# A change to a kernel

A Trainium2 kernel in Tile for eight cores. Each change is traced through the code before it is run; then its result is given, and at the end why.

## The inputs

From the reference program:

~~~python
D_MODEL = 2048
BATCH = 1
SEQ = 256
DEPTH = 2
CHUNK = 64
EPS = 1e-6
N_EVEN = (DEPTH + 1) // 2
N_ODD = DEPTH // 2
GMLP_BLOCK = 128
A_HEADS = 8
A_HEAD_DIM = D_MODEL // 2 // A_HEADS
D_A = A_HEADS * A_HEAD_DIM
POOL_WINDOWS = (2, 4, 8, 16)
B_GROUPS = len(POOL_WINDOWS)
B_GROUP_DIM = D_MODEL // 2 // B_GROUPS
D_B = B_GROUPS * B_GROUP_DIM
C_HEADS = 16
Q_LORA = 512
KV_LORA = 512
NOPE_DIM = 128
ROPE_DIM = 64
V_DIM = 128
ROPE_THETA = 10000.0
Q_BLOCK = 128
D_FF = -(-8 * D_MODEL // (3 * 256)) * 256
kernel_name = "hybrid_gmlp_pool_mla_stream_trunk"
_drawn_inputs = setup_float32
def setup_float32(seed: int = 0) -> dict:
    key = jax.random.key(0)
    ks = jax.random.split(key, 24)
    f32 = jnp.float32
    def w(k, shape, fan_in):
        return jax.random.normal(k, shape, f32) * (fan_in ** -0.5)
    def gain(k, shape):
        return 1.0 + 0.05 * jax.random.normal(k, shape, f32)
    return {
        'x': jax.random.normal(ks[0], (BATCH, SEQ, D_MODEL), f32),
        'g_mix': gain(ks[1], (DEPTH, D_MODEL)),
        'g_ffn': gain(ks[2], (DEPTH, D_MODEL)),
        'g_final': gain(ks[3], (D_MODEL,)),
        'w_in_ab': w(ks[4], (N_EVEN, D_MODEL, 2 * D_A + D_B), D_MODEL),
        'g_v': gain(ks[5], (N_EVEN, D_A)),
        'w_s': w(ks[6], (N_EVEN, A_HEADS, GMLP_BLOCK, GMLP_BLOCK), GMLP_BLOCK),
        'b_s': 1.0 + 0.1 * jax.random.normal(ks[7], (N_EVEN, A_HEADS, GMLP_BLOCK), f32),
        'w_pool': w(ks[8], (N_EVEN, B_GROUPS, B_GROUP_DIM, B_GROUP_DIM), B_GROUP_DIM),
        'pool_scale': 1.0 + 0.1 * jax.random.normal(ks[9], (N_EVEN, D_B), f32),
        'w_out_ab': w(ks[10], (N_EVEN, D_A + D_B, D_MODEL), D_A + D_B),
        'w_in_c': w(ks[11], (N_ODD, D_MODEL, Q_LORA + KV_LORA + ROPE_DIM), D_MODEL),
        'g_cq': gain(ks[12], (N_ODD, Q_LORA)),
        'g_ckv': gain(ks[13], (N_ODD, KV_LORA)),
        'w_uq': w(ks[14], (N_ODD, Q_LORA, C_HEADS * (NOPE_DIM + ROPE_DIM)), Q_LORA),
        'w_ukv': w(ks[15], (N_ODD, KV_LORA, C_HEADS * (NOPE_DIM + V_DIM)), KV_LORA),
        'w_out_c': w(ks[16], (N_ODD, C_HEADS * V_DIM, D_MODEL), C_HEADS * V_DIM),
        'w_gate': w(ks[17], (DEPTH, D_MODEL, D_FF), D_MODEL),
        'w_up': w(ks[18], (DEPTH, D_MODEL, D_FF), D_MODEL),
        'w_down': w(ks[19], (DEPTH, D_FF, D_MODEL), D_FF),
    }
def setup_float32(seed=0):
    import zlib
    import numpy as np
    out = dict(_drawn_inputs(seed))
    spreads = {}
    factors = {'g_v': 3.106, 'g_cq': 8.0, 'g_ckv': 6.845}
    for name, (base, spread) in spreads.items():
        noise = np.random.default_rng([zlib.crc32(name.encode()), seed]).standard_normal(out[name].shape)
        drawn = base * np.exp(spread * noise) if base else spread * noise
        out[name] = __import__('jax').numpy.asarray(drawn.astype(out[name].dtype))
    for name, factor in factors.items():
        out[name] = (out[name] * factor).astype(out[name].dtype)
    return out
def setup_inputs():
    return {k: jnp.asarray(v).astype(jnp.bfloat16) for k, v in setup_float32(0).items()}
~~~

## The kernel

This version passes the check below.

~~~python
import numpy as np
from contextlib import ExitStack
from concourse import mybir
import concourse.bass as bass
from concourse.libnrt import PhysicalAddress, get_dma_mask_from_physical, logical_to_physical_core_id
BF = mybir.dt.bfloat16
HF = mybir.dt.float16
F32 = mybir.dt.float32
ALU = mybir.AluOpType
ACTF = mybir.ActivationFunctionType
AX = mybir.AxisListType
BACKLOG = 2.6
NSEM = 37
A8 = ("core_a", "core_b", "hbm")
GROUPS = [list(range(8))]
EPS = 1e-6
WINDOWS = (2, 4, 8, 16)
def input_shard_spec():
    return {
        "g_ffn": (None, A8),
        "g_final": (A8,),
        "g_v": (None, A8),
        "w_s": (None, A8, None, None),
        "b_s": (None, A8, None),
        "w_pool": (None, ("core_a", "core_b"), None, "hbm"),
        "pool_scale": (None, A8),
        "w_out_ab": (None, None, A8),
        "w_uq": (None, None, A8),
        "w_ukv": (None, None, A8),
        "w_out_c": (None, None, A8),
        "w_gate": (None, None, A8),
        "w_up": (None, None, A8),
    }
def band_table():
    t = np.arange(256)
    out = np.zeros((4, 128, 384), np.float16)
    for g, win in enumerate(WINDOWS):
        b = np.zeros((256, 256), np.float32)
        for tt in t:
            cnt = min(tt + 1, win)
            b[max(0, tt - win + 1):tt + 1, tt] = 1.0 / cnt
            b[tt, tt] -= 1.0
        out[g, :, 0:256] = b[0:128, :]
        out[g, :, 256:384] = b[128:256, 128:256]
    return out
def rope_table():
    pos = np.arange(256, dtype=np.float32)
    inv = (10000.0 ** (-np.arange(0, 64, 2, dtype=np.float32) / 64)).astype(np.float32)
    ang = inv[:, None] * pos[None, :]
    c, s = np.cos(ang), np.sin(ang)
    cos = np.concatenate([c, c, c, c], 0)
    sin = np.concatenate([-s, s, -s, s], 0)
    key = np.stack([np.concatenate([c, c], 0).T.reshape(2, 128, 64), np.concatenate([-s, s], 0).T.reshape(2, 128, 64)], 2)
    key = key.transpose(1, 0, 2, 3).reshape(128, 256)
    return np.concatenate([cos, sin, key], 1).astype(np.float32)
def kernel(tc, ins, outs):
    nc = tc.nc
    out = outs[0]
    ET = mybir.EngineType
    es = ExitStack()
    with es:
        W = es.enter_context(tc.sbuf_pool(name="w", bufs=1))
        C = es.enter_context(tc.sbuf_pool(name="c", bufs=1))
        T = es.enter_context(tc.sbuf_pool(name="t", bufs=2))
        P = es.enter_context(tc.psum_pool(name="p", bufs=1))
        es.enter_context(tc.manual_schedule(engines={ET.PE, ET.SP, ET.Pool, ET.DVE, ET.Activation}))
        band_d = nc.inline_tensor(band_table().reshape(4 * 128, 384), name="bandtab")
        rope_d = nc.inline_tensor(rope_table(), name="ropetab")
        eye_d = nc.inline_tensor(np.eye(128, dtype=np.float32), name="eyetab")
        def gup(nm, dt=F32):
            return P.tile([128, 512 if dt == F32 else 1024], dt, name=nm, tag="gu", bufs=6)
        def sm(nm, dt=F32):
            return P.tile([128, 512 if dt == F32 else 1024], dt, name=nm, tag="sm", bufs=2)
        SYNC = mybir.DependencyInfo(mybir.DependencyClass.Sync, mybir.DependencyReason.DATA)
        queue = []
        def ld(o, i, cost, limit=BACKLOG, after=None):
            d = nc.sync.dma_start(out=o, in_=i)
            if after is not None:
                tc.add_manual_dep(d.ins, after.ins.name, SYNC)
            queue.append((d, cost))
            total = 0.0
            for prev, c in reversed(queue):
                total += c
                if total > limit:
                    if prev is not d:
                        tc.add_manual_dep(d.ins, prev.ins.name, SYNC)
                    break
            return d
        w8 = W.tile([128, 16, 256], BF, name="xinw", tag="w_oc")
        xtw = W.tile([128, 2, 16, 128], HF, name="xtw", tag="wd0")
        xt = [xtw[:, b] for b in range(2)]
        xin = w8[:].rearrange("p k n -> p (k n)").rearrange("p (b f) -> p b f", b=2)
        eye = C.tile([128, 128], F32, name="eye")
        eyeb = C.tile([128, 128], BF, name="eyeb")
        gm = C.tile([16, 128], BF, name="gm")
        gr = C.tile([16, 128], BF, name="gr")
        gf = C.tile([128, 32], F32, name="gf")
        nc.sync.dma_start(out=eye[:], in_=eye_d[:, :])
        nc.scalar.dma_start(out=gm[:], in_=ins["g_mix"][0].rearrange("(j p) -> j p", p=128))
        ld(xin[:, 0, :], ins["x"][0, 0:128, :], 1.45, 99)
        nc.scalar.dma_start(out=xin[:, 1, :], in_=ins["x"][0, 128:256, :])
        pid = nc.sync.partition_id()
        G_MIX1, G_FFN, G_V, G_POOL, G_C = 16, 18, 22, 23, 24
        s1 = W.tile([128, 24 * 512], BF, name="s1", tag="s1")
        w_in = s1[:, 0:8192].rearrange("p (k n) -> p k n", k=16)
        w_oab = s1[:, 8192:12288].rearrange("p (k n) -> p k n", k=16)
        winab = ins["w_in_ab"][0].rearrange("(k p) n -> p k n", p=128)
        for kk in range(0, 16, 8):
            ld(w_in[:, kk:kk + 8, 256:384], winab[:, kk:kk + 8, bass.ds(1024 + pid * 128, 128)], 1.46, 99)
        ws_in = C.tile([128, 128], BF, name="ws_in")
        band = C.tile([128, 384], HF, name="band")
        wp = C.tile([128, 2, 128], BF, name="wp")
        bsb = C.tile([128, 128], BF, name="bsb")
        xown = C.tile([128, 2, 256], BF, name="xown")
        small = [
            lambda: nc.sync.dma_start(out=ws_in[:], in_=ins["w_s"][0, 0]),
            lambda: nc.sync.dma_start(out=band[:], in_=band_d[bass.ds((pid // 2) * 128, 128), :]),
            lambda: nc.sync.dma_start(out=wp[:], in_=ins["w_pool"][0, 0].rearrange("(k p) n -> p k n", p=128)),
            lambda: nc.sync.dma_start(out=gr[0:2, :], in_=ins["g_mix"][1, bass.ds(pid * 256, 256)].rearrange("(j p) -> j p", p=128)),
        ]
        for kk in range(0, 16, 8):
            ld(w_in[:, kk:kk + 8, 0:256], winab[:, kk:kk + 8, bass.ds(2048 + (pid // 2) * 256, 256)], 1.57, 5.0)
            small[kk // 4]()
            small[kk // 4 + 1]()
        ld(w_in[:, 0:8, 384:512], winab[:, 0:8, bass.ds(pid * 128, 128)], 1.46, 5.0)
        nc.sync.dma_start(out=bsb[:], in_=ins["b_s"][0, 0:1, :].to_broadcast([128, 128]))
        ld(w_in[:, 8:16, 384:512], winab[:, 8:16, bass.ds(pid * 128, 128)], 1.46, 5.0)
        ld(xown[:], ins["x"][0, :, bass.ds(pid * 256, 256)].rearrange("(b p) f -> p b f", p=128), 0.3)
        oab4 = ins["w_out_ab"][0].rearrange("(k p) n -> p k n", p=128)
        for kk in (8, 12, 0, 4):
            ld(w_oab[:, kk:kk + 4, :], oab4[:, kk:kk + 4, :], 0.8, 5.0)
        def load_gu(layer, after=None):
            wg = W.tile([128, 16, 704], BF, name=f"wg{layer}", tag="wg")
            wu = W.tile([128, 16, 704], BF, name=f"wu{layer}", tag="wu")
            g4 = ins["w_gate"][layer].rearrange("(k p) n -> p k n", p=128)
            u4 = ins["w_up"][layer].rearrange("(k p) n -> p k n", p=128)
            for kt in range(16):
                limit = BACKLOG if kt > 6 else 2.2 if layer == 0 else 1.2
                ld(wg[:, kt, :], g4[:, kt, :], 0.55, limit, after=after if layer == 1 and kt == 5 else None)
                ld(wu[:, kt, :], u4[:, kt, :], 0.55, limit)
            return wg, wu
        def load_wd(layer, wd):
            src = ins["w_down"][layer].rearrange("(r f) n -> r f n", r=8)[:, :, bass.ds(pid * 256, 256)]
            for i in range(5):
                for h in range(2):
                    r = 2 * i + h
                    ld(wd[:, 4 + 8 * i + 4 * h:8 + 8 * i + 4 * h, :], src[4 * h:4 * h + 4, 128 * i:128 * i + 128, :].rearrange("r p n -> p r n"), 0.8)
                    if r < 8:
                        ld(wd[16 * r:16 * r + 16, 0:4, :], src[r, 640:704, :].rearrange("(p q) n -> p q n", q=4), 0.1)
        zero = C.tile([128, 256], BF, name="zero")
        nc.vector.memset(zero[:], 0.0)
        wcount = [0]
        def warm(n):
            wcount[0] += 1
            pw = sm(f"warm{wcount[0]}")
            for i in range(n):
                nc.tensor.matmul(pw[:, 0:256], zero[:, 0:128], zero[:], start=i == 0, stop=i == n - 1, skip_group_check=True)
        warm(16)
        nc.scalar.preload_act_table(ACTF.Gelu_apprx_tanh)
        nc.vector.tensor_copy(eyeb[:], eye[:])
        pgr = sm("pgr", BF)
        nc.tensor.transpose(pgr[:, 0:16], gm[:], eyeb[0:16, 0:16])
        nc.vector.tensor_copy(gf[:, 0:16], pgr[:, 0:16])
        stats = []
        for i in range(2):
            st = C.tile([128, 2, 128], F32, name=f"stat{i}")
            nc.gpsimd.memset(st[:], 0.0)
            if i == 0:
                nc.gpsimd.memset(st[32:33], 1.0)
            stats.append(st)
        qr = [C.tile([128, 256], HF, name=f"qr{h}") for h in range(2)]
        for h in range(2):
            nc.gpsimd.memset(qr[h][:], 0.0)
        xa = [C.tile([128, 16, 128], HF, name=f"xa{b}") for b in range(2)]
        xb = [C.tile([128, 16, 128], HF, name=f"xb{b}", tag=f"xb{b}") for b in range(2)]
        act = [[C.tile([128, 8, 2, 128], HF, name=f"act{b}{i}") for i in range(2)] for b in range(2)]
        act4 = C.tile([128, 8, 256], HF, name="act4")
        at = C.tile([128, 4, 256], HF, name="at_tail")
        a8 = act[0][0][:].rearrange("p r j t -> p r (j t)")
        y8 = act[0][1][:].rearrange("p r j t -> p r (j t)")
        ob8 = act[1]
        cbuf = [act4[:, :, b * 128:b * 128 + 128] for b in range(2)]
        vst = C.tile([128, 8, 2], F32, name="vst")
        fst = [C.tile([128, 8, 1], F32, name=f"fst{b}") for b in range(2)]
        BK = lambda b: slice(b * 128, b * 128 + 128)
        cur = {}
        def open_cc(n, shared):
            cm = tc.collective(replica_groups=GROUPS, shared_outs=shared, sems=n)
            cur["cm"] = cm
            cur["cc"] = cm.__enter__()
            cur["i"] = 0
        def close_cc():
            cur["cm"].__exit__(None, None, None)
        open_cc(NSEM, [t[:] for t in (*xa, *xb, at, *act[0], *act[1], act4, vst, *fst, stats[0], stats[1])])
        nc.gpsimd.dma_start(out=gr[2:6, :], in_=ins["g_ffn"][:, :].rearrange("l (j p) -> (l j) p", p=128))
        nc.gpsimd.dma_start(out=gr[6:7, :], in_=ins["g_v"][:, :])
        nc.gpsimd.dma_start(out=gr[7:8, :], in_=ins["pool_scale"][:, :])
        nc.gpsimd.dma_start(out=gr[8:12, :], in_=ins["g_cq"][0].rearrange("(k p) -> k p", p=128))
        nc.gpsimd.dma_start(out=gr[12:16, :], in_=ins["g_ckv"][0].rearrange("(k p) -> k p", p=128))
        epst = C.tile([128, 1], F32, name="epst")
        nc.gpsimd.memset(epst[:], EPS)
        onesf = C.tile([128, 128], F32, name="onesf")
        nc.gpsimd.memset(onesf[:], 1.0)
        onesb = C.tile([128, 128], BF, name="onesb")
        nc.gpsimd.memset(onesb[:], 1.0)
        onesD = C.tile([128, 1], F32, name="onesD")
        nc.gpsimd.memset(onesD[:], 1.0 / 2048)
        SM2 = 192.0
        ind = C.tile([128, 130], F32, name="ind")
        nc.gpsimd.memset(ind[:], 0.0)
        nc.gpsimd.memset(ind[0:16, 1:130], 1.0 / 512)
        nc.gpsimd.memset(ind[0:12, 1:130], 0.0)
        nc.gpsimd.memset(ind[0:12, 0:1], SM2 / 512)
        nc.gpsimd.memset(ind[0:8, 1:130], EPS / 2048)
        nc.gpsimd.memset(ind[0:8, 0:1], EPS * SM2 / 2048)
        nc.gpsimd.memset(ind[32:33, 1:130], EPS * EPS)
        nc.gpsimd.memset(ind[32:33, 0:1], EPS * EPS * SM2)
        ind8 = C.tile([128, 1], F32, name="ind8")
        nc.gpsimd.memset(ind8[:], 0.0)
        nc.gpsimd.memset(ind8[0:8, :], 1.0 / 2048)
        negt = C.tile([128, 64], BF, name="negt")
        nc.gpsimd.memset(negt[:], 0.0)
        nc.gpsimd.memset(negt[0:1, :], -1.0e30)
        indm = C.tile([128, 128], BF, name="indm")
        nc.gpsimd.memset(indm[:], 0.0)
        nc.gpsimd.memset(indm[0:1, 0:64], 1.0)
        def ag(dst, src, pat="R p f -> S p R f", **kw):
            cc = cur["cc"]
            s = cc.sems[cur["i"]]
            cur["i"] += 1
            n = cc.remote_dma_broadcast_einops(dst, src, remote_sem=s, repeat=pat, **kw)
            cc.wait_inc(s, n, acquire=[dst])
        STAT = "R p f -> S (R p) f"
        def mm(o, l, r, st, sp):
            nc.tensor.matmul(o, l, r, start=st, stop=sp, skip_group_check=True)
        newton = [0]
        def rsqrt_dve(o, ms, n, scale=1.0):
            newton[0] += 1
            xx = C.tile([128, n], F32, name=f"nwx{newton[0]}", tag=f"nwx{n}", bufs=2)
            ii = C.tile([128, n], mybir.dt.int32, name=f"nwi{newton[0]}", tag=f"nwi{n}", bufs=2)
            yy = C.tile([128, n], F32, name=f"nwy{newton[0]}", tag=f"nwy{n}", bufs=2)
            nc.vector.tensor_scalar(xx[:], ms, scale, EPS, ALU.mult, ALU.add)
            nc.vector.tensor_single_scalar(ii[:], xx[:].bitcast(mybir.dt.int32), 1, op=ALU.logical_shift_right)
            nc.vector.tensor_scalar(o.bitcast(mybir.dt.int32), ii[:], -1.0, float(0x5f1ffff9), ALU.mult, ALU.add)
            for c0, c1 in ((0.703952253, 0.703952253 * 2.38924456), (0.5, 1.5)):
                nc.vector.tensor_mul(yy[:], o, o)
                nc.vector.scalar_tensor_tensor(yy[:], yy[:], -c0, xx[:], ALU.mult, ALU.mult)
                nc.vector.scalar_tensor_tensor(o, yy[:], c1, o, ALU.add, ALU.mult)
        def rsqrt_ln(o, ms, bias=None):
            nc.scalar.activation(o, ms, ACTF.Ln, bias=epst[:, 0:1] if bias is None else bias)
            nc.scalar.activation(o, o, ACTF.Exp, scale=-0.5)
        def send_stat(sqs, stat, b, nm, row0=0):
            ps = sm("ss_" + nm)
            for j, s in enumerate(sqs):
                mm(ps[:, 0:128], onesb[:], s, j == 0, j == len(sqs) - 1)
            row = T.tile([1, 128], F32, name="row_" + nm, tag="row")
            nc.vector.tensor_copy(row[:], ps[0:1, 0:128])
            ag(stat[row0:row0 + 8, b, :], row[:], STAT)
        def diag_row(cols, nm):
            n = len(cols)
            pr = sm("row_" + nm)
            for b, col in enumerate(cols):
                dg = T.tile([128, 128], F32, name=f"dg_{nm}{b}", tag="dg", bufs=2)
                nc.vector.tensor_scalar_mul(dg[:], eye[:], col)
                mm(pr[:, BK(b)], onesf[:], dg[:], b == 0, b == n - 1)
            rs = C.tile([128, n * 128], F32, name="rsr_" + nm, tag=f"rsr{n}", bufs=4 // n)
            nc.scalar.copy(rs[:], pr[:, 0:n * 128])
            return rs
        def stat_col(stat, b, nm):
            ps = sm("col_" + nm)
            mm(ps[:, 0:1], stat[:, b, :], onesD[:], True, True)
            rc = C.tile([128, 1], F32, name="rc_" + nm)
            return ps, rc
        xss = C.tile([128, 2], F32, name="xss")
        sqx = W.tile([128, 2048], BF, name="sqx", tag="wmix")
        for b in range(2):
            if b == 0:
                nc.scalar.activation(sqx[:], xin[:, b, :], ACTF.Square, accum_out=xss[:, b:b + 1])
            for q in range(2):
                ptx = gup(f"ptx{b}{q}", BF)
                for k in range(8):
                    kt = 8 * q + k
                    nc.tensor.transpose(ptx[:, BK(k)], xin[:, b, kt * 128:kt * 128 + 128], eyeb[:])
                if b == 1 and q == 1:
                    for k in range(4, 8):
                        nc.scalar.activation(xt[b][:, 8 + k, :], ptx[:, BK(k)], ACTF.Copy, scale=gf[:, 8 + k:9 + k])
                for k in range(0, 4 if b == 1 and q == 1 else 8, 4):
                    kt = 8 * q + k
                    nc.vector.tensor_mul(xt[b][:, kt:kt + 4, :], ptx[:, k * 128:k * 128 + 512].rearrange("p (k t) -> p k t", k=4), gf[:, kt:kt + 4].unsqueeze(2).to_broadcast([128, 4, 128]))
        nc.scalar.activation(sqx[:], xin[:, 1, :], ACTF.Square, accum_out=xss[:, 1:2])
        rsc = C.tile([128, 2], F32, name="rsc")
        rsqrt_dve(rsc[:], xss[:], 2, 1.0 / 2048)
        pv_ = gup("pvv")
        for b in range(2):
            for kt in range(16):
                mm(pv_[:, BK(b)], xt[b][:, kt, :], w_in[:, kt, 256:384], b == 0 and kt == 0, kt == 15)
        vt = C.tile([128, 2, 128], F32, name="vt", tag="sB")
        vh_ = C.tile([128, 2, 128], HF, name="vh_")
        vss = C.tile([128, 2], F32, name="vss")
        vsq = C.tile([128, 2, 128], F32, name="vsq", tag="sE")
        for b in range(2):
            nc.scalar.activation(vt[:, b, :], pv_[:, BK(b)], ACTF.Gelu_apprx_tanh, scale=rsc[:, b:b + 1])
            nc.scalar.activation(vsq[:, b, :], vt[:, b, :], ACTF.Square, accum_out=vss[:, b:b + 1])
        ag(vst[:], vss[:])
        pws = sm("wst", BF)
        nc.tensor.transpose(pws[:, 0:128], ws_in[:], eyeb[:])
        wst = C.tile([128, 128], BF, name="wst")
        nc.vector.tensor_copy(wst[:], pws[:, 0:128])
        nc.vector.memset(wst[64:128, 0:64], 0.0)
        pz = [gup(f"pz{b}") for b in range(2)]
        zt = C.tile([128, 2, 256], HF, name="zt", tag="sG")
        for b in range(2):
            for kt in range(16):
                mm(pz[b][:, 0:256], xt[b][:, kt, :], w_in[:, kt, 0:256], kt == 0, kt == 15)
            if b == 0:
                rsr = diag_row([rsc[:, 0:1], rsc[:, 1:2]], "0")
            nc.vector.tensor_scalar_mul(zt[:, b, :], pz[b][:, 0:256], rsc[:, b:b + 1])
        vs2 = C.tile([128, 2], F32, name="vs2")
        rsv = C.tile([128, 2], F32, name="rsv")
        nc.vector.reduce_sum(vs2[:], vst[:].rearrange("p r b -> p b r"), axis=AX.X)
        rsqrt_dve(rsv[:], vs2[:], 2, 1.0 / 1024)
        pgr2 = sm("pgr2", BF)
        nc.tensor.transpose(pgr2[:, 0:16], gr[:], eyeb[0:16, 0:16])
        nc.scalar.copy(gf[:, 16:32], pgr2[:, 0:16])
        pu = gup("pu")
        def umm(k0):
            for b in range(2):
                for kt in range(k0, k0 + 8):
                    mm(pu[:, BK(b)], w_in[:, kt, 384:512], xt[b][:, kt, :], b == 0 and kt == 0, kt == 15)
        umm(0)
        pd = [gup(f"pd{c}") for c in range(2)]
        dt_ = C.tile([128, 2, 256], HF, name="dt", tag="sH")
        for c in range(2):
            mm(pd[c][:, 0:256], zt[:, 0, c * 128:c * 128 + 128], band[:, 0:256], True, False)
            mm(pd[c][:, 128:256], zt[:, 1, c * 128:c * 128 + 128], band[:, 256:384], False, True)
        nc.scalar.copy(dt_[:, 0, :], pd[0][:, 0:256])
        nc.scalar.copy(dt_[:, 1, :], pd[1][:, 0:256])
        umm(8)
        py = gup("py")
        for c in range(2):
            mm(py[:, 0:256], wp[:, c, :], dt_[:, c, :], c == 0, c == 1)
        for b in range(2):
            nc.vector.tensor_scalar_mul(vh_[:, b, :], vt[:, b, :], rsv[:, b:b + 1])
        yt = T.tile([128, 256], HF, name="yt", tag="ob")
        nc.vector.tensor_scalar_mul(yt[:], py[:, 0:256], gf[:, G_POOL:G_POOL + 1])
        ag(y8, yt[:])
        y_sent = cur["cc"].last_trigger
        u1 = C.tile([128, 256], F32, name="u1", tag="sC")
        ut = C.tile([128, 256], F32, name="ut", tag="sD")
        nc.vector.tensor_mul(u1[:], pu[:, 0:256], rsr[:])
        nc.scalar.activation(ut[:], u1[:], ACTF.Gelu_apprx_tanh)
        nc.scalar.preload_act_table(ACTF.Silu)
        pmix = gup("pmix")
        for b in range(2):
            mm(pmix[:, BK(b)], vh_[:, b, :], wst[:], b == 0, True)
        mg = C.tile([128, 2, 128], F32, name="mg", tag="sE")
        atile = T.tile([128, 256], HF, name="atile", tag="ob")
        nc.vector.scalar_tensor_tensor(mg[:], pmix[:, 0:256].rearrange("p (b t) -> p b t", b=2), gf[:, G_V:G_V + 1], bsb[:].unsqueeze(1).to_broadcast([128, 2, 128]), ALU.mult, ALU.add)
        nc.vector.tensor_mul(atile[:], mg[:].rearrange("p b t -> p (b t)"), ut[:])
        ag(a8, atile[:])
        ptr = sm("xtr", BF)
        res = C.tile([128, 2, 256], F32, name="res0", tag="res", bufs=2)
        resg = C.tile([128, 2, 256], F32, name="resg0", tag="resg", bufs=2)
        for j in range(2):
            for b in range(2):
                nc.tensor.transpose(ptr[:, j * 256 + b * 128:j * 256 + b * 128 + 128], xown[:, b, j * 128:j * 128 + 128], eyeb[:])
        nc.scalar.copy(res[:].rearrange("p j t -> p (j t)"), ptr[:, 0:512])
        for j in range(2):
            nc.gpsimd.tensor_scalar_mul(resg[:, j, :], res[:, j, :], gf[:, G_FFN + j:G_FFN + j + 1])
        wg0, wu0 = load_gu(0, y_sent)
        wd0 = W.tile([128, 6, 2048], BF, name="wd0", tag="wd0")
        for i in range(6):
            n = 128 if i < 5 else 64
            for h in range(2):
                ld(wd0[0:n, i, 1024 * h:1024 * h + 1024], ins["w_down"][0, bass.ds(pid * 704 + 128 * i, n), 1024 * h:1024 * h + 1024], 0.8 if i < 5 else 0.4)
        w_c = W.tile([128, 16, 128], BF, name="w_c")
        w_kr = W.tile([128, 16, 64], BF, name="w_kr")
        winc = ins["w_in_c"][0].rearrange("(k p) n -> p k n", p=128)
        for kk in range(0, 16, 4):
            ld(w_c[:, kk:kk + 4, :], winc[:, kk:kk + 4, bass.ds(pid * 128, 128)], 0.75)
            ld(w_kr[:, kk:kk + 4, :], winc[:, kk:kk + 4, 1024:1088], 0.4)
        w_uq = W.tile([128, 4, 384], BF, name="w_uq")
        for kk in range(0, 4, 2):
            ld(w_uq[:, kk:kk + 2, :], ins["w_uq"][0].rearrange("(k p) n -> p k n", p=128)[:, kk:kk + 2, :], 0.6)
        w_ukv = W.tile([128, 4, 512], BF, name="w_ukv")
        for kk in range(0, 4, 2):
            ld(w_ukv[:, kk:kk + 2, :], ins["w_ukv"][0].rearrange("(k p) n -> p k n", p=128)[:, kk:kk + 2, :], 0.8)
        ropet = C.tile([128, 2, 256], F32, name="ropet")
        ropek = C.tile([128, 2, 2, 64], F32, name="ropek")
        gfin = C.tile([128, 256], BF, name="gfin")
        ld(ropek[:].rearrange("p b a d -> p (b a d)"), rope_d[:, 512:768], 0.4)
        ld(ropet[:].rearrange("p a t -> p (a t)"), rope_d[:, 0:512], 0.8)
        ld(gfin[:], ins["g_final"][:].unsqueeze(0).to_broadcast([128, 256]), 0.2)
        state = {"res": res, "resg": resg}
        def project(late, early, gcol, gnext, dst, nm, mid=None):
            pm = [gup(f"pm{nm}{b}") for b in range(2)]
            res_o, resg_o = state["res"], state["resg"]
            res_n = C.tile([128, 2, 256], F32, name="res" + nm, tag="res", bufs=2)
            resg_n = C.tile([128, 2, 256], F32, name="resg" + nm, tag="resg", bufs=2)
            for b in range(2):
                for n, (w, r) in enumerate(early):
                    for j in range(2):
                        mm(pm[b][:, BK(j)], w[:, BK(j)], r(b), n == 0 and j == 0, False)
            sqs = []
            for b in range(2):
                for n, (w, r) in enumerate(late(b)):
                    if b == 1 and n == 20 and mid is not None:
                        mid(sqs)
                    for j in range(2):
                        mm(pm[b][:, BK(j)], w[:, BK(j)], r(b), n == 0 and j == 0 and not early, n == len(late(b)) - 1)
                pj = pm[b][:, 0:256].rearrange("p (j t) -> p j t", j=2)
                xg = T.tile([128, 2, 128], HF, name=f"xg_{nm}{b}", tag="xg")
                for j in range(2):
                    nc.vector.scalar_tensor_tensor(xg[:, j, :], pj[:, j, :], gf[:, gcol + j:gcol + j + 1], resg_o[:, j, BK(b)], ALU.mult, ALU.add)
                ag(dst[b][:].rearrange("p (r j) t -> p r (j t)", j=2), xg[:].rearrange("p j t -> p (j t)"))
                nc.vector.tensor_add(res_n[:, :, BK(b)], pj, res_o[:, :, BK(b)])
                sq = T.tile([128, 2, 128], BF, name=f"sq_{nm}{b}", tag="sq", bufs=4)
                nc.scalar.activation(sq[:], res_n[:, :, BK(b)], ACTF.Square)
                sqs.append([sq[:, j, :] for j in range(2)])
            def lazy():
                for j in range(2):
                    nc.gpsimd.tensor_scalar_mul(resg_n[:, j, :], res_n[:, j, :], gf[:, gnext + j:gnext + j + 1])
            state["res"], state["resg"], state["lazy"] = res_n, resg_n, lazy
            return sqs
        warm(10)
        sq1 = project(lambda b: [(w_oab[:, r, :], lambda b, r=r: a8[:, r, BK(b)]) for r in range(8)],
                      [(w_oab[:, 8 + r, :], lambda b, r=r: y8[:, r, BK(b)]) for r in range(8)], G_FFN, G_MIX1, xb, "1")
        SPLIT = 10
        acts = {}
        tail_act = C.tile([128, 2, 2, 128], HF, name="tail_act")
        nc.gpsimd.memset(tail_act[64:128, 0], 0.0)
        nc.gpsimd.memset(wd0[64:128, 5, :], 0.0)
        def ffn_up(layer, wg, wu, x2, sqs, stat, nm):
            wmix = W.tile([128, 16, 128], BF, name=f"wmix{layer}", tag="wmix")
            ps = [[gup(f"pg{nm}{b}{i}") for i in range(3)] if b == 0 or layer == 0 else None for b in range(2)]
            def mixcopy(k0, k1):
                nc.vector.tensor_copy(wmix[:, k0:k1, 0:64], wg[:, k0:k1, 640:704])
                nc.vector.tensor_copy(wmix[:, k0:k1, 64:128], wu[:, k0:k1, 640:704])
            def pairmm(b, i, kt):
                o = (i % 2) * 256
                p = ps[b][i // 2]
                x = x2[b][:, kt, :]
                mm(p[:, o:o + 128], wg[:, kt, i * 128:i * 128 + 128], x, kt == 0 and i % 2 == 0, kt == 15)
                mm(p[:, o + 128:o + 256], wu[:, kt, i * 128:i * 128 + 128], x, False, kt == 15)
            def mixmm(b, kt):
                mm(ps[b][2][:, 256:384], wmix[:, kt, :], x2[b][:, kt, :], False, kt == 15)
            def bank(b, i):
                for kt in range(SPLIT, 16):
                    pairmm(b, 2 * i, kt)
                    if i < 2:
                        pairmm(b, 2 * i + 1, kt)
                    else:
                        mixmm(b, kt)
            def finish(b, i, rs):
                p = ps[b][i][:].rearrange("p (a t) -> p a t", a=4)
                tg = T.tile([128, 2, 2, 128], HF, name=f"tg{nm}{b}{i}", tag="tg", bufs=2)
                nc.vector.tensor_mul(tg[:].rearrange("p i g t -> p (i g) t"), p, rs[:].unsqueeze(1).to_broadcast([128, 4, 128]))
                sg = T.tile([128, 2, 128], HF, name=f"sg{nm}{b}{i}", tag="sg", bufs=2)
                nc.scalar.activation(sg[:], tg[:, :, 0, :], ACTF.Silu)
                ta = T.tile([128, 2, 128], HF, name=f"a{nm}{b}{i}", tag="a", bufs=5)
                nc.vector.tensor_mul(ta[:], sg[:], tg[:, :, 1, :])
                out_in = (act[b][i][:].rearrange("p r i t -> p r (i t)"), ta[:].rearrange("p i t -> p (i t)"))
                if layer == 0:
                    acts[b, i] = ta
                else:
                    ag(*out_in)
            def finish_last(rss):
                tm = T.tile([128, 2, 3, 128], HF, name=f"tm{nm}", tag="tm", bufs=1)
                for b in range(2):
                    p = ps[b][2][:, 0:384].rearrange("p (a t) -> p a t", a=3)
                    nc.vector.tensor_mul(tm[:, b], p, rss[b][:].unsqueeze(1).to_broadcast([128, 3, 128]))
                sg = T.tile([128, 2, 128], HF, name=f"sgl{nm}", tag="sg", bufs=2)
                nc.scalar.activation(sg[:], tm[:, :, 0, :], ACTF.Silu)
                ta = T.tile([128, 2, 128], HF, name=f"al{nm}", tag="a", bufs=5)
                nc.vector.tensor_mul(ta[:], sg[:], tm[:, :, 1, :])
                if layer == 0:
                    acts["4"] = ta
                else:
                    ag(act4[:], ta[:].rearrange("p b t -> p (b t)"))
                uu = T.tile([64, 2, 128], HF, name=f"uu{nm}", tag="uu", bufs=1)
                nc.scalar.copy(uu[:], tm[64:128, :, 2, :])
                sgt = T.tile([64, 2, 128], HF, name=f"sgt{nm}", tag="sgt", bufs=1)
                nc.scalar.activation(sgt[:], tm[0:64, :, 2, :], ACTF.Silu)
                tt = tail_act[:, layer] if layer == 0 else tail_act[0:64, layer]
                nc.vector.tensor_mul(tail_act[0:64, layer], sgt[:], uu[:])
                if layer == 0:
                    acts["5"] = tt
                else:
                    ag(at[:], tt.rearrange("p b t -> p (b t)"), "R (p q) f -> S (R p) q f", sizes={"q": 4})
            cols, rss = [], []
            warm(12 if layer == 0 else 10)
            def some(b, k0, k1):
                for kt in range(k0, k1):
                    for i in range(5):
                        pairmm(b, i, kt)
            def norm(b):
                pcol, rc = stat_col(stat, b, f"{nm}{b}")
                if layer == 0:
                    rsqrt_dve(rc[:], pcol[:, 0:1], 1)
                else:
                    rsqrt_ln(rc[:], pcol[:, 0:1])
                cols.append(rc[:])
            if layer == 0:
                some(0, 0, 3)
                send_stat(sqs[0], stat, 0, f"{nm}0")
                some(0, 3, 4)
                some(1, 0, 1)
                send_stat(sqs[1], stat, 1, f"{nm}1")
                state["lazy"]()
                some(1, 1, 4)
                some(0, 4, 7)
                norm(0)
                some(1, 4, 7)
                norm(1)
                some(0, 7, SPLIT)
                rss = [diag_row([c], f"{nm}{n}") for n, c in enumerate(cols)]
                some(1, 7, SPLIT)
            else:
                send_stat(sqs[0], stat, 0, f"{nm}0")
                some(0, 0, 4)
                out_step(1)
                ps[1] = [gup(f"pg{nm}1{i}") for i in range(3)]
                some(0, 4, 7)
                send_stat(sqs[1], stat, 1, f"{nm}1")
                norm(0)
                some(0, 7, SPLIT)
                some(1, 0, 4)
                norm(1)
                some(1, 4, 7)
                rss = [diag_row([c], f"{nm}{n}") for n, c in enumerate(cols)]
                some(1, 7, SPLIT)
            mixcopy(0, SPLIT)
            for b in range(2):
                for kt in range(SPLIT):
                    mixmm(b, kt)
            mixcopy(SPLIT, 16)
            for b, i in ((0, 0), (0, 1), (0, 2), (1, 2), (1, 0), (1, 1)):
                bank(b, i)
                if i < 2:
                    finish(b, i, rss[b])
                elif b == 1:
                    finish_last(rss)
        ffn_up(0, wg0, wu0, xb, sq1, stats[1], "f0")
        nc.scalar.preload_act_table_set("natural_log_exp_and_others")
        def act_tiles(b):
            p01 = [(4 + 8 * (2 * i + e) + r, act[b][i][:, r, e, :]) for i in range(2) for r in range(8) for e in range(2)]
            p4 = [(36 + r, act4[:, r, BK(b)]) for r in range(8)] + [(q, at[:, q, BK(b)]) for q in range(4)]
            return p01 + p4 if b == 0 else p4 + p01
        gsel = C.tile([128, 1], F32, name="gsel")
        vpid = nc.vector.partition_id()
        nc.vector.tensor_copy(gsel[:], gf[:, bass.ds(vpid + G_C, 1)])
        eyeh = C.tile([128, 128], HF, name="eyeh")
        nc.vector.tensor_copy(eyeh[:], eye[:])
        halves = [[act[b][i][:].rearrange("p r j t -> p (r j t)").rearrange("p (j r t) -> p j r t", j=2, r=8) for i in range(2)] for b in range(2)]
        res_o, resg_o = state["res"], state["resg"]
        res_n = C.tile([128, 2, 256], F32, name="res2", tag="res", bufs=2)
        resg_n = C.tile([128, 2, 256], F32, name="resg2", tag="resg", bufs=2)
        sq2 = []
        def partials(b, g):
            j, q = g // 2, 4 * (g % 2)
            recv, send = halves[b]
            p = gup(f"dn{b}{g}")
            for c in range(4):
                f0 = (q + c) * 256 + j * 128
                for k in range(6):
                    r = acts[b, k // 2][:, k % 2, :] if k < 4 else acts[str(k)][:, b, :]
                    mm(p[:, BK(c)], wd0[:, k, f0:f0 + 128], r, c == 0 and k == 0, k == 5)
            dst = send[:, j, q:q + 4, :].rearrange("p r t -> p (r t)")
            if g % 2:
                h = p[:].rearrange("p (r t) -> p r t", r=4)
                nc.vector.tensor_copy(send[:, j, q:q + 2, :], h[:, 0:2])
                nc.scalar.copy(send[:, j, q + 2:q + 4, :], h[:, 2:4])
                cc = cur["cc"]
                sem = cc.sems[cur["i"]]
                cur["i"] += 1
                inc = cc.remote_dma_broadcast_einops(recv[:, j], send[:, j], remote_sem=sem, rearrange="R P S F -> S P R F")
                cc.wait_inc(sem, inc, acquire=[recv[:, j]])
            else:
                nc.scalar.copy(dst, p[:])
        def add_up(b):
            pm = gup(f"pm2{b}")
            recv = halves[b][0]
            for j in range(2):
                for r in range(8):
                    mm(pm[:, BK(j)], eyeh[:], recv[:, j, r, :], j == 0 and r == 0, r == 7)
            pj = pm[:, 0:256].rearrange("p (j t) -> p j t", j=2)
            xg = T.tile([128, 2, 128], HF, name=f"xg_2{b}", tag="xg")
            for j in range(2):
                nc.vector.scalar_tensor_tensor(xg[:, j, :], pj[:, j, :], gf[:, G_MIX1 + j:G_MIX1 + j + 1], resg_o[:, j, BK(b)], ALU.mult, ALU.add)
            ag(xa[b][:].rearrange("p (r j) t -> p r (j t)", j=2), xg[:].rearrange("p j t -> p (j t)"))
            nc.vector.tensor_add(res_n[:, :, BK(b)], pj, res_o[:, :, BK(b)])
            sq = T.tile([128, 2, 128], BF, name=f"sq_2{b}", tag="sq", bufs=4)
            nc.scalar.activation(sq[:], res_n[:, :, BK(b)], ACTF.Square)
            sq2.append([sq[:, j, :] for j in range(2)])
        def lazy2():
            for j in range(2):
                nc.gpsimd.tensor_scalar_mul(resg_n[:, j, :], res_n[:, j, :], gf[:, G_FFN + 2 + j:G_FFN + 3 + j])
        w_qq = W.tile([128, 2, 4, 2, 64], BF, name="w_qq", tag="wmix")
        w_qr, w_qs = w_qq[:, 0], w_qq[:, 1]
        uqh = w_uq[:].rearrange("p k (h n) -> p k h n", h=2)
        def prep_rope_weights():
            nc.vector.tensor_copy(w_qr, uqh[:, :, :, 128:192])
            nc.scalar.copy(w_qs[:, :, :, 0:32], uqh[:, :, :, 160:192])
            nc.scalar.copy(w_qs[:, :, :, 32:64], uqh[:, :, :, 128:160])
        state = {"res": res_n, "resg": resg_n, "lazy": lazy2}
        for g in range(4):
            partials(0, g)
        for g in range(2):
            partials(1, g)
        add_up(0)
        partials(1, 2)
        send_stat(sq2[0], stats[0], 0, "20")
        prep_rope_weights()
        partials(1, 3)
        warm(2)
        pck, pqk, prv, sqc = [None] * 2, [None] * 2, [None] * 2, []
        rc2 = C.tile([128, 2], F32, name="rc2")
        def latent(b):
            pck[b] = gup(f"pck{b}")
            for kt in range(16):
                mm(pck[b][:, 0:128], w_c[:, kt, :], xa[b][:, kt, :], kt == 0, kt == 15)
            ctb = T.tile([128, 128], HF, name=f"ctb{b}", tag="ctb")
            nc.vector.tensor_scalar_mul(ctb[:], pck[b][:, 0:128], gsel[:, 0:1])
            ag(cbuf[b], ctb[:])
            sq = T.tile([128, 128], BF, name=f"sqc{b}", tag="sqc")
            nc.scalar.activation(sq[:], pck[b][:, 0:128], ACTF.Square)
            sqc.append(sq)
        def rope_key(b):
            for kt in range(16):
                mm(pck[b][:, 128:192], xa[b][:, kt, :], w_kr[:, kt, :], False, kt == 15)
        def stream_stat(b):
            pm2 = sm(f"col_2{b}")
            mm(pm2[:, 0:1], stats[0][:, b, :], ind8[:], True, True)
            rsqrt_ln(rc2[:, b:b + 1], pm2[:, 0:1])
        qn = C.tile([128, 2, 256], HF, name="qn", tag="sC")
        kn = C.tile([128, 2, 256], HF, name="kn", tag="sD")
        kr = C.tile([128, 256], HF, name="kr")
        vb = C.tile([128, 2, 256], HF, name="vb", tag="sG")
        rsn = C.tile([128, 2, 130], F32, name="rsn")
        def up_q(b):
            c = cbuf[b]
            pqk[b] = gup(f"pqk{b}")
            for h in range(2):
                for k in range(4):
                    mm(pqk[b][:, 256 * h:256 * h + 128], w_uq[:, k, 192 * h:192 * h + 128], c[:, k, :], k == 0 and h == 0, k == 3)
                for k in range(4):
                    mm(pqk[b][:, 256 * h + 128:256 * h + 256], w_ukv[:, k, 256 * h:256 * h + 128], c[:, 4 + k, :], False, k == 3)
        def up_rv(b):
            c = cbuf[b]
            prv[b] = gup(f"prv{b}")
            for k in range(4):
                mm(prv[b][:, 0:128], w_qr[:, k].rearrange("p h n -> p (h n)"), c[:, k, :], k == 0, k == 3)
            for k in range(4):
                mm(prv[b][:, 128:256], w_qs[:, k].rearrange("p h n -> p (h n)"), c[:, k, :], False, k == 3)
            for k in range(4):
                vv = w_ukv[:, k, :].rearrange("p (h n) -> p h n", h=2)[:, :, 128:256]
                mm(prv[b][:, 256:512], c[:, 4 + k, :], vv, False, k == 3)
        def up_stats(b):
            pms = sm(f"pms{b}")
            mm(pms[:, 0:2], stats[0][:, b, :], ind[:, 0:2], True, True)
            mm(pms[:, 2:130], ind[:, 2:130], stats[0][:, b, :], False, True)
            nc.scalar.activation(rsn[:, b, :], pms[:, 0:130], ACTF.Ln)
            nc.scalar.activation(rsn[:, b, :], rsn[:, b, :], ACTF.Exp, scale=-0.5)
        khs = [None, None]
        def key_rot(b):
            kk = T.tile([128, 3, 64], F32, name=f"kk{b}", tag="tm", bufs=1)
            kh = khs[b] = T.tile([128, 2, 64], HF, name=f"kh{b}", tag="kh", bufs=2)
            p, rc = pck[b][:, 128:192], rc2[:, b:b + 1]
            nc.vector.scalar_tensor_tensor(kk[:, 0, :], p, rc, ropek[:, b, 0, :], ALU.mult, ALU.mult)
            nc.vector.scalar_tensor_tensor(kk[:, 1, 0:32], p[:, 32:64], rc, ropek[:, b, 1, 0:32], ALU.mult, ALU.mult)
            nc.vector.scalar_tensor_tensor(kk[:, 1, 32:64], p[:, 0:32], rc, ropek[:, b, 1, 32:64], ALU.mult, ALU.mult)
            nc.vector.tensor_add(kh[:], kk[:, 0:1, :].to_broadcast([128, 2, 64]), kk[:, 1:2, :].to_broadcast([128, 2, 64]))
        def key_turn(b):
            pkt = sm(f"pkt{b}", HF)
            nc.tensor.transpose(pkt[:, 0:128], khs[b][:].rearrange("p a d -> p (a d)"), eyeh[:])
            nc.scalar.copy(kr[:, BK(b)], pkt[:, 0:128])
        def q_evac(b):
            q4 = pqk[b][:].rearrange("p (h a t) -> p h a t", h=2, a=2)
            nc.scalar.copy(qn[:, :, BK(b)], q4[:, :, 0, :])
        def r_evac(b):
            q12 = T.tile([128, 2, 128], F32, name=f"q12{b}", tag="q12", bufs=1)
            nc.vector.tensor_mul(q12[:], prv[b][:, 0:256].rearrange("p (a t) -> p a t", a=2), ropet[:, :, BK(b)])
            nc.vector.tensor_add(qr[0][0:64, BK(b)], q12[0:64, 0, :], q12[0:64, 1, :])
            nc.gpsimd.tensor_add(qr[1][64:128, BK(b)], q12[64:128, 0, :], q12[64:128, 1, :])
        def v_evac(b):
            nc.scalar.activation(vb[:, b, :], prv[b][:, 256:512], ACTF.Copy, scale=rsn[:, b, 1:2])
        def k_evac(b):
            q4 = pqk[b][:].rearrange("p (h a t) -> p h a t", h=2, a=2)
            nc.vector.tensor_mul(kn[:, :, BK(b)], q4[:, :, 1, :], rsn[:, b, 2:130].unsqueeze(1).to_broadcast([128, 2, 128]))
        mx = C.tile([128, 2, 2], F32, name="mx")
        nm_ = C.tile([128, 2, 2], F32, name="nmx")
        ssum = C.tile([128, 2, 2], F32, name="ssum")
        rinv = C.tile([128, 2, 2], F32, name="rinv")
        pSs = [None, None]
        def scores(b):
            nk = 128 * (b + 1)
            pSs[b] = gup(f"pS{b}")
            for h in range(2):
                o = h * nk
                mm(pSs[b][:, o:o + nk], qn[:, h, BK(b)], kn[:, h, 0:nk], h == 0, False)
                mm(pSs[b][:, o:o + nk], qr[h][:, BK(b)], kr[:, 0:nk], False, False)
                mm(pSs[b][:, o + nk - 64:o + nk], indm[:], negt[:], False, True)
        pts_, pt_ = [None, None], [None, None]
        def softmax_a(b):
            nk = 128 * (b + 1)
            s3 = pSs[b][:, 0:2 * nk].rearrange("p (h k) -> p h k", h=2)
            pt = pt_[b] = T.tile([128, 2, nk], HF, name=f"pt{b}", tag="tg", bufs=2)
            nc.vector.reduce_max(mx[:, b, :], s3, axis=AX.X)
            nc.vector.tensor_scalar(nm_[:, b, :], mx[:, b, :], rsn[:, b, 0:1], -1.0, ALU.mult, ALU.mult)
            for h in range(2):
                nc.scalar.activation(pt[:, h, :], s3[:, h, :], ACTF.Exp, bias=nm_[:, b, h:h + 1], scale=rsn[:, b, 0:1], accum_out=ssum[:, b, h:h + 1])
        def softmax_b(b):
            nb = b + 1
            pts = pts_[b] = T.tile([128, 2, nb, 128], HF, name=f"pts{b}", tag="tg", bufs=2)
            nc.vector.reciprocal(rinv[:, b, :], ssum[:, b, :])
            for h in range(2):
                dg = T.tile([128, 128], HF, name=f"dgp{b}{h}", tag="dgp")
                nc.vector.tensor_scalar_mul(dg[:], eyeh[:], rinv[:, b, h:h + 1])
                pT = sm(f"pT{b}{h}")
                for k in range(nb):
                    mm(pT[:, BK(k)], pt_[b][:, h, BK(k)], dg[:], k == 0, True)
                src = pT[:, 0:nb * 128]
                if h == 0:
                    nc.scalar.copy(pts[:, h].rearrange("p k t -> p (k t)"), src)
                else:
                    nc.vector.tensor_copy(pts[:, h].rearrange("p k t -> p (k t)"), src)
        def attend_b(b):
            po = gup(f"po{b}")
            for h in range(2):
                for k in range(b + 1):
                    mm(po[:, BK(h)], vb[:, k, BK(h)], pts_[b][:, h, k, :], h == 0 and k == 0, k == b)
            ob = T.tile([128, 256], HF, name=f"ob{b}", tag="ob")
            nc.vector.tensor_copy(ob[:], po[:, 0:256])
            ag(ob8[b][:].rearrange("p r h t -> p r (h t)"), ob[:])
        w_oc = W.tile([128, 16, 256], BF, name="w_oc", tag="w_oc")
        oc4 = ins["w_out_c"][0].rearrange("(k p) n -> p k n", p=128)
        for kk in range(0, 16, 4):
            ld(w_oc[:, kk:kk + 4, :], oc4[:, kk:kk + 4, :], 0.8, 1.7)
        wg1, wu1 = load_gu(1)
        s1b = W.tile([128, 24 * 512], BF, name="s1b", tag="s1")
        wd1 = s1b[:, 0:44 * 256].rearrange("p (k n) -> p k n", k=44)
        load_wd(1, wd1)
        latent(0)
        add_up(1)
        send_stat([sqc[0][:]], stats[0], 0, "c0", 8)
        stream_stat(0)
        rope_key(0)
        key_rot(0)
        up_q(0)
        send_stat(sq2[1], stats[0], 1, "21")
        up_stats(0)
        up_rv(0)
        q_evac(0)
        k_evac(0)
        key_turn(0)
        r_evac(0)
        latent(1)
        scores(0)
        softmax_a(0)
        send_stat([sqc[1][:]], stats[0], 1, "c1", 8)
        state["lazy"]()
        rope_key(1)
        stream_stat(1)
        v_evac(0)
        softmax_b(0)
        attend_b(0)
        key_rot(1)
        up_q(1)
        up_stats(1)
        up_rv(1)
        key_turn(1)
        q_evac(1)
        k_evac(1)
        r_evac(1)
        scores(1)
        softmax_a(1)
        res_p, resg_p = state["res"], state["resg"]
        res3 = C.tile([128, 2, 256], F32, name="res3", tag="res", bufs=2)
        pm3, sq3 = [None] * 2, []
        def out_step(b):
            for r in range(8):
                for h in range(2):
                    for j in range(2):
                        mm(pm3[b][:, BK(j)], w_oc[:, 2 * r + h, BK(j)], ob8[b][:, r, h, :], r + h + j == 0, r == 7 and h == 1)
            pj = pm3[b][:, 0:256].rearrange("p (j t) -> p j t", j=2)
            xg = T.tile([128, 2, 128], HF, name=f"xg_3{b}", tag="xg")
            for j in range(2):
                nc.vector.scalar_tensor_tensor(xg[:, j, :], pj[:, j, :], gf[:, G_FFN + 2 + j:G_FFN + 3 + j], resg_p[:, j, BK(b)], ALU.mult, ALU.add)
            ag(xb[b][:].rearrange("p (r j) t -> p r (j t)", j=2), xg[:].rearrange("p j t -> p (j t)"))
            nc.vector.tensor_add(res3[:, :, BK(b)], pj, res_p[:, :, BK(b)])
            sq = T.tile([128, 2, 128], BF, name=f"sq_3{b}", tag="sq", bufs=4)
            nc.scalar.activation(sq[:], res3[:, :, BK(b)], ACTF.Square)
            sq3.append([sq[:, j, :] for j in range(2)])
        pm3[0] = gup("pm30")
        out_step(0)
        softmax_b(1)
        v_evac(1)
        attend_b(1)
        pm3[1] = gup("pm31")
        state["res"] = res3
        ffn_up(1, wg1, wu1, xb, sq3, stats[1], "f1")
        nc.scalar.preload_act_table_set("natural_log_exp_and_others")
        pf = [gup(f"pf{b}") for b in range(2)]
        for b in range(2):
            for j in range(2):
                mm(pf[b][:, BK(j)], state["res"][:, j, BK(b)], eye[:], j == 0, False)
            for n, (kt, r) in enumerate(act_tiles(b)):
                mm(pf[b][:, 0:256], r, wd1[:, kt, :], False, n == 43)
            xo = T.tile([128, 256], HF, name=f"xo{b}", tag="xg")
            fss = C.tile([128, 1], F32, name=f"fss{b}")
            fsq = T.tile([128, 256], F32, name=f"fsq{b}", tag="q12", bufs=1)
            nc.scalar.activation(fsq[:], pf[b][:, 0:256], ACTF.Square, accum_out=fss[:])
            ag(fst[b][:], fss[:])
            nc.vector.tensor_mul(xo[:], pf[b][:, 0:256], gfin[:])
            ag(xa[b][:].rearrange("p (r j) t -> p r (j t)", j=2), xo[:])
            frs = C.tile([128, 1], F32, name=f"frs{b}")
            nc.vector.reduce_sum(frs[:], fst[b][:].rearrange("p r o -> p (r o)"), axis=AX.X)
            nc.scalar.activation(frs[:], frs[:], ACTF.Ln, bias=epst[:, 0:1], scale=1.0 / 2048)
            nc.scalar.activation(frs[:], frs[:], ACTF.Exp, scale=-0.5)
            yo = C.tile([128, 2048], BF, name=f"yo{b}", tag=f"xb{b}")
            xaf = xa[b][:].rearrange("p k t -> p (k t)")
            rows = out[0, b * 128:b * 128 + 128, :]
            nc.vector.tensor_scalar_mul(yo[:, 0:768], xaf[:, 0:768], frs[:])
            nc.sync.dma_start(out=rows[:, 0:768], in_=yo[:, 0:768])
            nc.scalar.activation(yo[:, 1536:2048], xaf[:, 1536:2048], ACTF.Copy, scale=frs[:, 0:1])
            nc.vector.tensor_scalar_mul(yo[:, 768:1536], xaf[:, 768:1536], frs[:])
            nc.scalar.dma_start(out=rows[:, 768:2048], in_=yo[:, 768:2048])
        close_cc()
~~~

## The check

Each version is built for the chip and then run in the instruction-level simulator with its race detector on. The run must end, and the outputs must be finite and agree with the reference within bounds. A version can fail by a data race, a semaphore race, a deadlock, NaN or inf, wrong values, a read of memory that it has not written, or a refusal by the build. The simulator fills memory that was never written with NaN and refuses most reads of bytes that still belong to an earlier tile. Tile gives a tile its slot at its first write; tiles of one tag take their slots in the order in which the code first writes them, while other ready work may be reordered; a deadlock over slots is found when the kernel is built. The race detector takes semaphore waits and drains, with what follows from them, as order. Queue order serves between TensorE's matmuls and transposes, except in the row-tile case below; on another engine it does not order a compute instruction's write after an earlier compute instruction's read, whatever the distance. It also counts as data races, when nothing orders them, two engines on one PSUM bank and 32-partition quadrant, reads included; two matmuls from different row tiles of one tiling mode into one bank and quadrant; and two Pool instructions in which different Q7 cores both read or both write the same 16 partitions, the cores being counted from each operand's start partition. A wait on an engine's compute instruction covers its earlier compute instructions. Most reads of SBUF or PSUM bytes last written under another tensor's name are refused, padding included.

## Change 1, to the kernel above

~~~diff
--- before.py
+++ after.py
@@ -567,16 +567,14 @@
                     mm(p[:, BK(c)], wd0[:, k, f0:f0 + 128], r, c == 0 and k == 0, k == 5)
             dst = send[:, j, q:q + 4, :].rearrange("p r t -> p (r t)")
             if g % 2:
-                h = p[:].rearrange("p (r t) -> p r t", r=4)
-                nc.vector.tensor_copy(send[:, j, q:q + 2, :], h[:, 0:2])
-                nc.scalar.copy(send[:, j, q + 2:q + 4, :], h[:, 2:4])
+                nc.scalar.copy(dst, p[:])
                 cc = cur["cc"]
                 sem = cc.sems[cur["i"]]
                 cur["i"] += 1
                 inc = cc.remote_dma_broadcast_einops(recv[:, j], send[:, j], remote_sem=sem, rearrange="R P S F -> S P R F")
                 cc.wait_inc(sem, inc, acquire=[recv[:, j]])
             else:
-                nc.scalar.copy(dst, p[:])
+                nc.vector.tensor_copy(dst, p[:])
         def add_up(b):
             pm = gup(f"pm2{b}")
             recv = halves[b][0]
@@ -741,11 +739,13 @@
         wd1 = s1b[:, 0:44 * 256].rearrange("p (k n) -> p k n", k=44)
         load_wd(1, wd1)
         latent(0)
+        stream_stat(0)
+        warm(3)
+        send_stat([sqc[0][:]], stats[0], 0, "c0", 8)
         add_up(1)
-        send_stat([sqc[0][:]], stats[0], 0, "c0", 8)
-        stream_stat(0)
         rope_key(0)
         key_rot(0)
+        warm(4)
         up_q(0)
         send_stat(sq2[1], stats[0], 1, "21")
         up_stats(0)
@@ -757,14 +757,15 @@
         latent(1)
         scores(0)
         softmax_a(0)
+        rope_key(1)
+        stream_stat(1)
         send_stat([sqc[1][:]], stats[0], 1, "c1", 8)
         state["lazy"]()
-        rope_key(1)
-        stream_stat(1)
+        key_rot(1)
         v_evac(0)
+        warm(3)
         softmax_b(0)
         attend_b(0)
-        key_rot(1)
         up_q(1)
         up_stats(1)
         up_rv(1)
~~~

### Trace

1. The diff, in order.
   - Hunk 1, `partials`: odd `g` has one ScalarE copy of `p` into `dst`, and even `g` moves to VectorE. It touches the `gu` banks `dn{b}{g}` and `send[:, j]`.
   - Hunk 2: `stream_stat(0)` now precedes the "c0" send and `add_up(1)`. `warm(3)` and `warm(4)` are added (`sm` tag). It touches `stats[0][:, 0, :]`, `rc2` and the order of two sends.
   - Hunk 3: `rope_key(1)` and `stream_stat(1)` now precede the "c1" send. `key_rot(1)` precedes `v_evac(0)`, and `warm(3)` is added. It touches `stats[0][:, 1, :]`, `pck[1]`, `kk` and `kh`.

2. Hunk 1: does every byte of `send[:, j]` still get written before its DMA? For g=0, j=0, q=0, VectorE writes r 0..3; for g=1, q=4, ScalarE writes r 4..7. g=2 and g=3 do the same for j=1. The send of `send[:, j]` reads both halves, so Tile makes it wait on both engines. `dst` is 512 fp16 in SBUF and `p[:]` is 512 fp32, one bank. VectorE and ScalarE may both read PSUM. Each bank now has one reader, so the earlier two-engine read of an odd bank is gone. Closed.

3. Semaphore indices: `s = cc.sems[cur["i"]]` advances once per `ag`. The "c0" send and `add_up(1)`'s `xa[1]` send exchange indices, identically on all cores. No send is added, so 37 still serves. Closed.

4. `sm` slots around `stream_stat(0)`: the tag has two. `col_20` is read by the `Ln` in `rsqrt_ln`, the warm tile has no reader, and `ss_c0` is read by the `row` copy. None of those reads depends on a later matmul. `warm` reads `zero`, written at the start. No slot cycle here.

5. `stream_stat(0)`: is its input present? It runs `mm(pm2[:, 0:1], stats[0][:, b, :], ind8[:], True, True)`. Rows 0:8 come from `send_stat(sq2[0], stats[0], 0, "20")`, whose `wait_inc(..., acquire=[dst])` is earlier. The remaining rows were set by `memset`. `ind8` is zero outside rows 0:8, so rows 8:16 contribute zero whether old or new. Values hold.

6. Who else may write those bytes during that read? The stationary operand is all 128 partitions, so rows 8:16 are read although their weight is zero. The "c0" call, `send_stat([sqc[0][:]], stats[0], 0, "c0", 8)`, has every core R write row 8+R of `stats[0]`, columns b=0, on every core S. Before the change, the local wait for all "c0" rows came before `stream_stat(0)`. Now the read comes first and that wait follows it.

7. Does anything hold a peer's "c0" write until this core has read? The peer's row needs its `sqc[0]`, hence its `latent(0)`, hence `xa[0]` with this core's slice, sent in `add_up(0)`. In the new order the peer's own `stream_stat(0)` also needs this core's "20" row, sent before `latent(0)`. Even a wait on this core's `cbuf[0]` slice would lead back only to `latent(0)`. All of these precede this core's `stream_stat(0)` matmul, and no message goes out after it that a peer awaits before "c0". The local acquire orders only the receiver's later reads. One collective is opened for the whole kernel, and the printed `ag` has no handshake per send. The remote write to rows 8:16 and the matmul read are unordered.

8. The same for b=1. `stream_stat(1)` reads `stats[0][:, 1, :]` after "21" but before "c1". A peer's "c1" needs `xa[1]`, sent in this core's `add_up(1)`, and slices of `cbuf[0]` sent earlier; neither follows this core's read. Second instance. `up_stats(0)` and `up_stats(1)` still run after both sends of their block and are clean.

9. `key_rot(1)` earlier: `pck[1][:, 128:192]` was written by `rope_key(1)`, and `rc2[:, 1:2]` by `stream_stat(1)`, both above it. `kk` (tag `tm`, one slot) was last used by `key_rot(0)`, whose readers are earlier on VectorE. `kh` has two slots. `key_turn(1)` still comes later. Closed.

10. `warm(4)` before `up_q(0)` and `warm(3)` before `softmax_b(0)` take `sm` slots whose previous holders (`ss_c0`, `ss_c1` and neighbours) are emptied by reads earlier in the code. Closed.

11. Weighing: values, slots and semaphore counts hold. The fault is the remote "c0" write into rows 8:16 of `stats[0]` against the full-height read in `stream_stat(0)`, repeated for "c1". The data is harmless because the weights are zero, but the overlap in bytes is real and nothing printed orders it. The forecast is a data race on SBUF, met first at `stream_stat(0)`. The remaining doubt is an unseen handshake inside the remote broadcast.

Verdict before the run: it fails with a data race (chance of passing: 17 in 100).

### Result

The version failed with a data race.

~~~text
concourse.bass_interp.WorkerRaceCondition: Worker process crashed during simulation: 1 (exit code 1), 2 (exit code 1), 3 (exit code 1), 4 (exit code 1), 5 (exit code 1), 6 (exit code 1), 7 (exit code 1), 8 (exit code 1)
Worker 1 raised bass_rust.RaceCondition: Multi-core race on stat0_167: prior op issued by core 5, current op issued by core 0 (detected on core 0)
READ(stat0_167) without proper synchronization with prior op WRITE(stat0_167) that updates collective_14_88 to 2, but this READ only waited on collective_14_88 >= 0.
Prior Instruction I-1478 :  PL RemoteDMABroadcastHostgenTriggerAnt wait:S[DVE_88]>=98 out=[dt.float32@stat0_167_set+2048:[[256, 8], [1, 128]]] in=[dt.float32@row_c0_1476_set:[[128, 1], [1, 128]]] contiguous_bytes=512 remote_sem=115 remote_sem_name=collective_14_88 local_sem_update=SyncUpdate(sync_type='semaphore', id=161, ant_name='DMAHOSTGEN3_88', update_mode='sem-add-imm', update_value=16, update_reg=None) src_stride_d=0 src_stride_i=0 src_stride_j=0 dst_stride_s=262144 dst_stride_i=0 dst_stride_j=0 dim_i=1 dim_j=1 dst_shared=False cce=0 cce_dtype=0 replica_group_size=8 port_peer_only=False  [cut]
Current Instruction I-1467 :  PE Matmult wait:S[DVE_88]>=95 out=[dt.float32@col_20_1466_set:[[512, 128], [1, 1]]] in=[dt.float32@ind8_214_set:[[1, 128], [1, 1]], dt.float32@stat0_167_set:[[256, 128], [1, 128]]] start_tensor_calc=True stop_tensor_calc=True tile_size=(128, 128) tile_position=(0, 0)  update:S[PE_88]++1 layer=timed_kernel
Prior Instruction Traceback:
File "kernel.py", line 744, in kernel
send_stat([sqc[0][:]], stats[0], 0, "c0", 8)
File "kernel.py", line 258, in send_stat
ag(stat[row0:row0 + 8, b, :], row[:], STAT)
File "kernel.py", line 231, in ag
n = cc.remote_dma_broadcast_einops(dst, src, remote_sem=s, repeat=pat, **kw)
~~~

## Trying a fix

Steps 6 to 8 found it: I-1467 is the full-height matmul of `stream_stat(0)`, and I-1478 is core 5's "c0" write, at `stat0_167_set+2048` over 8 partitions. A repair must keep the read off rows 8:16. Slicing both operands to 0:8 serves both blocks and keeps the new order.

~~~diff
--- before.py
+++ after.py
@@ -629,5 +629,5 @@
         def stream_stat(b):
             pm2 = sm(f"col_2{b}")
-            mm(pm2[:, 0:1], stats[0][:, b, :], ind8[:], True, True)
+            mm(pm2[:, 0:1], stats[0][0:8, b, :], ind8[0:8, :], True, True)
             rsqrt_ln(rc2[:, b:b + 1], pm2[:, 0:1])
         qn = C.tile([128, 2, 256], HF, name="qn", tag="sC")
~~~

The read now covers only rows 0:8, filled by "20" and "21", and the dropped weights were zero. Sending "c0" before `add_up(1)` could expose `act[1][0]` to a peer's `attend_b(0)`, but that peer's TensorE first runs `latent(1)`, which waits for this core's `xa[1]`. Eight-row matmuls start at partition 0, and their `sm` slots are emptied by ScalarE or VectorE reads. Passing is likely; doubt remains about the narrower row tile. Chance of passing: 87 in 100.

The patched version passed the check.

The run confirms that reading rows 0:8 removes the overlap in both blocks, and that the eight-row matmuls and their `sm` slots are accepted; the patched version was not run on a chip. The patch cures the fault, adds no wait and keeps every line of the change. The forecast's "A repair must keep the read off rows 8:16" is too strict: by the rule below, putting the "c0" and "c1" sends back before the reads would also order each pair, but would give up that part of the change; no run here tried it. The `xa[1]` argument in the forecast agrees with the pass, but no run tested it, or any hunk, alone.

## Why change 1 failed

A peer's push into bytes that a local read touches must be ordered with that read, and the message names a pair that nothing orders. In the form used here `wait_inc` executes nothing, and through `acquire=[dst]` later accesses to those rows wait, not earlier ones. Before the change the send came first, so the matmul waited for the full count.

On a chip rows 8:16 hold either the memset zeros or finite sums of squares and are multiplied by zero, so the result is unchanged and only the checker objects.

The trace in hindsight. The forecast was right, and steps 6 and 7 decided it.

Step 7 is false in one phrase: "The local acquire orders only the receiver's later reads". With `acquire=`, later writes of the buffer wait too; the finding does not depend on it.

Step 11's doubt, "an unseen handshake inside the remote broadcast", is settled: the detector found none for this pair. Step 8's second fault, `stream_stat(1)` against "c1", was never reported by a run; the same repaired line removes it in the patched version.

To carry over. When a read of a buffer filled by peers' pushes is moved ahead of a send into it, compare the rows it spans with those the peers will write, counting zero-weighted rows, and look for a message sent after the read that the peers must await.
